# A change to a kernel

A Trainium2 kernel in raw Bass for eight cores. Each change is traced through the code before it is run; then its result is given, and at the end why.

## The inputs

From the reference program:

~~~python
D_MODEL = 1024
BATCH = 8
SEQ = 4096
DEPTH = 4
DEC_BATCH = 32
DEC_SEQ = 32
PAST_LEN = 4096
CHUNK = 64
N_MIXERS = 3
EXPAND = 2
D_INNER = EXPAND * D_MODEL
POOL_WINDOWS = (2, 4, 8, 16)
N_POOL_GROUPS = len(POOL_WINDOWS)
POOL_GROUP = D_INNER // N_POOL_GROUPS
POOL_HIST = max(POOL_WINDOWS) - 1
CONV_WIDTH = 31
CONV_HIST = CONV_WIDTH - 1
SGU_CHUNK = 128
SGU_HEADS = 4
SGU_HEAD_DIM = D_INNER // SGU_HEADS
RMS_EPS = 1e-6
LN_EPS = 1e-5
N_POOL = (DEPTH + 2) // 3
N_CONV = (DEPTH + 1) // 3
N_SGU = DEPTH // 3
kernel_name = 'hybrid_pool_conv_sgu_streaming_step'
def setup_inputs(seed: int = 0) -> dict:
    key = jax.random.key(seed)
    ks = jax.random.split(key, 24)
    nrm = jax.random.normal
    f32 = jnp.float32
    D, E = D_MODEL, D_INNER
    return {
        'x_prompt': nrm(ks[0], (BATCH, SEQ, D), f32),
        'x_sample': nrm(ks[1], (DEC_BATCH, DEC_SEQ, D), f32),
        'state_pool': nrm(ks[2], (N_POOL, DEC_BATCH, POOL_HIST, E), f32),
        'state_conv': 0.5 * nrm(ks[3], (N_CONV, DEC_BATCH, CONV_HIST, E), f32),
        'norm_g': 1.0 + 0.02 * nrm(ks[4], (DEPTH, D), f32),
        'pool_in_w': nrm(ks[5], (N_POOL, D, 2 * E), f32) * D ** -0.5,
        'pool_w': nrm(ks[6], (N_POOL, N_POOL_GROUPS, POOL_GROUP, POOL_GROUP), f32) * POOL_GROUP ** -0.5,
        'pool_scale': 1.0 + 0.02 * nrm(ks[7], (N_POOL, E), f32),
        'pool_out_w': nrm(ks[8], (N_POOL, E, D), f32) * E ** -0.5,
        'conv_in_w': nrm(ks[9], (N_CONV, D, 3 * E), f32) * D ** -0.5,
        'conv_w': nrm(ks[10], (N_CONV, CONV_WIDTH, E), f32) * CONV_WIDTH ** -0.5,
        'conv_b': 0.02 * nrm(ks[11], (N_CONV, E), f32),
        'conv_norm_g': 1.0 + 0.02 * nrm(ks[12], (N_CONV, E), f32),
        'conv_norm_b': 0.02 * nrm(ks[13], (N_CONV, E), f32),
        'conv_out_w': nrm(ks[14], (N_CONV, E, D), f32) * E ** -0.5,
        'sgu_in_w': nrm(ks[15], (N_SGU, D, 3 * E), f32) * D ** -0.5,
        'sgu_norm_g': 1.0 + 0.02 * nrm(ks[16], (N_SGU, E), f32),
        'sgu_norm_b': 0.02 * nrm(ks[17], (N_SGU, E), f32),
        'sgu_w': nrm(ks[18], (N_SGU, SGU_HEADS, SGU_CHUNK, SGU_CHUNK), f32) * SGU_CHUNK ** -0.5,
        'sgu_b': 1.0 + 0.02 * nrm(ks[19], (N_SGU, SGU_HEADS, SGU_CHUNK), f32),
        'sgu_out_w': nrm(ks[20], (N_SGU, E, D), f32) * E ** -0.5,
        'final_g': 1.0 + 0.02 * nrm(ks[21], (D,), f32),
    }
~~~

## The kernel

This version passes the check below. Parts that the changes do not touch are left out, as marked.

~~~python
import numpy as np
from contextlib import ExitStack
import concourse.bass as bass
import concourse.mybir as mybir
from concourse.bass_utils import run_bass_kernel_spmd
F32 = mybir.dt.float32
BF16 = mybir.dt.bfloat16
ALU = mybir.AluOpType
AF = mybir.ActivationFunctionType
D = 1024
E = 2048
SEQ = 4096
NCORE = 8
NSAMP = 4
SLEN = 32
NTOK = SEQ + NSAMP * SLEN
T = 384
NG = NTOK // T
LASTG = NG - 1
NTOT = 4 * NG
PROMPT_LAST = 256
RMS_EPS = 1e-6
LN_EPS = 1e-5
POOL_WINDOWS = (2, 4, 8, 16)
CPAD = 31
AGW = PROMPT_LAST + NSAMP * (CPAD + SLEN)
ASCW = CPAD + SEQ + NSAMP * (CPAD + SLEN)
ASW = AGW + 7
SEQN = 31 + T
SEGS = 31 + SLEN
SEQS0 = 31 + PROMPT_LAST
SEQSW = SEQS0 + NSAMP * SEGS
NRES = 16
NRING = 5
NSEQ = 3
NAGB = 3
NASH = 3
NWD = 3
NYM = 18
NBIG = 22
NXR = 5
NZP = 5
NGL = 2
NCAST = 8
NSTAGE = 3
NSTC = 4
P_NORMG = 0
P_FINALG = P_NORMG + 32
P_PSCALE = P_FINALG + 8
P_CONVW = P_PSCALE + 32
P_CONVB = P_CONVW + 512
P_CONVNG = P_CONVB + 16
P_CONVNB = P_CONVNG + 16
P_SGG = P_CONVNB + 16
P_SGB = P_SGG + 16
NPAR = P_SGB + 16
B_RATIO = 0
B_IDENT = B_RATIO + 64
NBC = B_IDENT + 32
B_BSB = NBC
B_MASK = B_BSB + 512
B_SGG = B_MASK + 128
B_SGB = B_SGG + 2048
NBCD = B_SGB + 2048
PIECE = 256
FIRST_RING = ((1, 4), (1, 5), (1, 6), (1, 7))
def chunk_names():
    out = []
    def pool(j):
        for gq in range(4):
            out.extend([("wg", j, gq), ("wt", j, gq, 0), ("wt", j, gq, 1)])
        out.extend(("pz", j, c) for c in range(8))
        out.extend(("po", j, m) for m in range(8))
        out.extend(("pu", j, c) for c in range(8))
# ... lines 75 to 85 left out
CHUNKS = chunk_names()
CHUNK = {name: i for i, name in enumerate(CHUNKS)}
NCH = len(CHUNKS)
STAGED = [c for gq in range(4) for c in (("wg", 0, gq), ("wt", 0, gq, 0), ("wt", 0, gq, 1))]
STAGED += [("pz", 0, c) for c in range(8)]
CASTS = [("po", 0, m) for m in range(8)]
# ... lines 92 to 97 left out
CASTNO = {name: i for i, name in enumerate(CASTS)}
def layer(n):
    return n // NG
def group(n):
    return n % NG
# ... lines 103 to 119 left out
RESIDENT = [
# ... lines 121 to 125 left out
def resident_before(l, name):
    return next(c for c in RESIDENT[l - 1] if resident_slot(c) == resident_slot(name))
def stages():
    def norm(n, part):
        if n >= NTOT:
            return
        if part == "sq":
            yield ("sq", n, 0)
            yield ("sq", n, 1)
        elif part == "ms":
            yield ("ms", n, 0)
            yield ("root", n, 0)
        else:
            yield ("h", n, part)
            if part == 1 and 0 < n < NTOT - 1 and layer(n - 1) != 1:
                yield ("xin", n + 1, 0)
    def outs(n, ms):
        for m in ms:
            yield ("out", n, m)
            yield ("add", n, m)
            if m > 0:
                yield ("store", n, m - 1)
# ... lines 148 to 180 left out
    def cast(n, i):
        for k in casts.get((layer(n), group(n), i), []):
            yield ("cast", n, k)
    def pool(n):
        l, g = layer(n), group(n)
        for ct in range(16):
# ... lines 187 to 194 left out
            if n == 0 and ct == 8:
                yield ("wm", 0, 0)
            first = 8 if n == 1 else 2
            late = range(2 * (ct - first) - 2, 2 * (ct - first)) if n > 0 and first < ct < first + 5 else ()
            yield ("sum", n, ct)
            for m in late[:1]:
                yield ("add", n - 1, m)
            if ct > 0:
                yield ("gate", n, ct - 1)
            elif g > 0:
                yield ("gate", n - 1, 15)
            for m in late[1:]:
                yield ("add", n - 1, m)
            yield ("diff", n, ct)
            for m in late:
                yield ("fin_sq" if l == 3 and g > 0 else "store", n - 1, m)
            yield from cast(n, ct)
            if n == LASTG and ct % 2 == 1:
                yield ("swap", n, ct // 2)
            if n > 0 and first <= ct < first + 4:
                yield ("out", n - 1, 2 * (ct - first))
                yield ("out", n - 1, 2 * (ct - first) + 1)
            if l == 3 and g > 0:
                if ct == 7:
                    yield ("fin_ms", n - 1, 0)
                    yield ("fin", n - 1, 0)
                if ct in (8, 9):
                    yield ("y", n - 1, ct - 8)
            if l == 3 and ct == 12 and g < LASTG:
                yield ("res", n, 0)
            if ct == 8:
                yield from norm(n + 1, "sq")
            if ct == 10:
                yield from norm(n + 1, "ms")
            if ct in (11, 12):
                yield from norm(n + 1, ct - 11)
            if g == LASTG and ct % 2 == 1:
                yield ("us", n, ct // 2)
        if g == LASTG:
            yield ("gate", n, 15)
    ZSTEP = {9: (0, 3), 10: (3, 6), 11: (6, 9), 12: (9, 12), 13: (12, 16)}
    CENTRE = {4: (0, 2), 5: (2, 7), 6: (7, 12), 7: (12, 16)}
    def behind(what, n, s, lag):
        m, ct = (n, s - lag) if s >= lag else (n - 1, s + 16 - lag)
        if layer(m) == 1:
            yield (what, m, ct)
    def normed(n, s):
        if layer(n) != 1:
            return
        if s == 4:
            yield ("mean", n, 0)
            yield ("mean_out", n, 0)
        if s in CENTRE:
            for j in range(*CENTRE[s]):
                yield ("centre", n, j)
                if j > 1:
                    yield ("sqsum", n, j - 1)
        if s == 7:
            yield ("sqsum", n, 15)
        if s == 8:
            yield ("var", n, 0)
            yield ("rstd", n, 0)
        if s in ZSTEP:
            for ct in range(*ZSTEP[s]):
                yield ("z", n, ct)
                yield ("swish", n, ct)
    def conv(n):
        g = group(n)
        for s in range(16):
            yield from behind("csum", n, s, 5)
            yield ("gl", n, s)
            yield ("a", n, s)
            yield from behind("taps", n, s, 4)
            yield from behind("wd", n, s, 1)
            yield from behind("get", n, s, 1)
            yield from normed(n - 1, s)
            yield from cast(n, s)
            if g == LASTG and s % 2 == 1:
                yield ("swap", n, s // 2)
            if 8 <= s < 12:
                yield ("sqs", n + 1, s - 8)
            if 9 <= s < 13:
                yield ("mss", n + 1, s - 9)
            if s == 12:
                yield ("root", n + 1, 0)
            if s in (14, 15):
                yield from norm(n + 1, s - 14)
            if s == 1 and g > 0:
                yield ("xin", n + 1, 0)
            if g == 0:
                if s == 0:
                    yield ("res", n - 1, 0)
                if s in (1, 2):
                    yield from outs(n - 1, range(4 * s - 4, 4 * s))
                if s == 3:
                    yield ("store", n - 1, 7)
            else:
                if s == 13:
                    yield ("res", n - 1, 0)
                if s == 15:
                    yield from outs(n - 1, (0, 1))
                if s < 3 and g > 1:
                    yield from outs(n - 2, (2 * s + 2, 2 * s + 3))
                if s == 3 and g > 1:
                    yield ("store", n - 2, 7)
    def conv_drain(n):
        for s in range(5):
            yield ("csum", n, 11 + s)
            if s == 4:
                yield ("vs", n + 1, 0)
            if s < 4:
                yield ("taps", n, 12 + s)
            if s == 0:
                yield ("wd", n, 15)
                yield ("get", n, 15)
            if s < 3:
                yield from outs(n - 1, (2 * s + 2, 2 * s + 3))
        yield ("store", n - 1, 7)
        yield ("mean", n, 0)
        yield ("mean_out", n, 0)
        yield ("vs", n + 1, 1)
        yield ("vn", n + 1, 0)
        for j in range(8):
            yield ("centre", n, j)
        for j in range(8):
            yield ("var16", n, j)
        for j in range(8, 16):
            yield ("centre", n, j)
        yield ("vs", n + 1, 2)
        yield ("vn", n + 1, 1)
        for j in range(8, 16):
            yield ("var16", n, j)
        yield ("rstd", n, 0)
        yield ("res", n, 0)
        for ct in range(16):
            yield ("z", n, ct)
            yield ("swish", n, ct)
        yield ("bias", n, 0)
    FOLDSTEP = {2: 0, 5: 1, 8: 2, 11: 3}
    def sgu(n):
        l, g = layer(n), group(n)
        if g == LASTG:
            yield ("stb", 1, 0)
        if g > 0:
# ... lines 339 to 343 left out
            yield ("vn", n, 1)
        yield from outs(n - 1, (0, 1))
        yield ("ss", n, 0)
        yield ("vn", n, 2)
        yield from outs(n - 1, (2, 3))
        yield ("ss", n, 1)
        yield from outs(n - 1, (4, 5))
        yield ("ss", n, 2)
        yield from outs(n - 1, (6, 7))
        for ct in range(16):
            yield ("z", n, ct)
            yield ("su", n, ct)
            if n == 2 * NG and ct == 0:
                yield ("xin", n + 1, 0)
            if g == LASTG and ct % 2 == 1:
                yield ("swap", n, (0, 2, 1, 3, 4, 6, 5, 7)[ct // 2])
            if ct == 0:
                yield ("store", n - 1, 7)
            if g == LASTG and ct < 8:
                yield ("affine", n, 2 * ct)
                yield ("affine", n, 2 * ct + 1)
# ... lines 365 to 369 left out
            if ct in (8, 9):
                yield from norm(n + 1, ct - 8)
            if g == LASTG and ct in FOLDSTEP:
                yield ("fold", 1, FOLDSTEP[ct])
    yield from start()
# ... lines 375 to 394 left out
def ring_chunks(what, n, i):
    if what == "fold":
        return [("wg", n, i), ("wt", n, i, 0), ("wt", n, i, 1)]
    if what == "out":
        return [(("po", 0, i), ("co", i), ("so", i), ("po", 1, i))[layer(n)]]
    if what == "z" and layer(n) == 1 and i % 2 == 0:
        return [("cz", i // 2)]
    if what == "z" and layer(n) == 2 and i % 2 == 0:
        return [("sz", i // 2)]
    if what == "us":
        return [("pu", 0 if layer(n) == 0 else 1, i)]
    return []
def ring_plan():
    order, place = [], {}
    for what, n, i in stages():
        for r, name in enumerate(ring_chunks(what, n, i)):
            place[(what, n, i, r)] = len(order)
            order.append(name)
    return order, place
class Marks:
    def __init__(self, known):
        self.known = known
        self.count = {}
        self.table = {}
    def up(self, name, *key):
        self.count[name] = self.count.get(name, 0) + 1
        self.table[key] = self.count[name]
        return 1
    def dma(self, name, *key):
        self.count[name] = self.count.get(name, 0) + 16
        self.table[key] = self.count[name]
        return 16
    def at(self, *key):
        return self.known[key] if self.known else 1
    def note(self, key, value):
        self.table[key] = value
class Waiter:
    def __init__(self, engine):
        self.engine = engine
        self.seen = {}
    def wait_ge(self, sem, value):
        if self.seen.get(id(sem), 0) < value:
            self.seen[id(sem)] = value
            self.engine.wait_ge(sem, value)
class Banks:
    def __init__(self):
        self.turn = 0
        self.holder = {}
    def next(self):
        b = self.turn
        self.turn = (b + 1) % 6
        return b
    def take(self, key, bank):
        before = self.holder.get(bank)
        self.holder[bank] = key
        return before
def emptied_by_act(key):
    if key[0] in ("v", "z", "gl", "vq", "vhist", "us", "ms", "fin", "mean", "var", "taps"):
        return True
    return key[0] == "ss" and key[-1] == 3
def build_once(known):
    nc = bass.Bass("TRN2", target_bir_lowering=False)
    C = Marks(known)
    ring_order, ring_place = ring_plan()
    def dram(name, shape, dt, kind):
        return nc.dram_tensor(name, shape, dt, kind=kind).ap()
# ... lines 461 to 475 left out
    def sb(name, shape, dt):
        return es.enter_context(nc.sbuf_tensor(name, shape, dt))
    def semaphore(name):
        return es.enter_context(nc.semaphore(name))
    ps = es.enter_context(nc.psum_tensor("ps", [128, 4096], F32))
# ... lines 481 to 484 left out
    ym = sb("ym", [128, NYM, T], BF16)
# ... lines 486 to 491 left out
    ones_e = sb("ones_e", [128, 128], BF16)
    ones_1 = sb("ones_1", [128, 128], BF16)
    epsb = sb("epsb", [128, 2], F32)
    RW = (212863 - 12 - (NRES + NRING) * 4096 - 12288 - 12352 - NYM * 768 - NXR * 1536 - 1536 - 32
          - (NPAR + NBC) * 4 - 2048 - 768 - 8) // 128 * 32
    R = sb("scratch", [128, RW], F32)
    RB = R[:, :].bitcast(BF16)
    def rf(off, n):
        assert off % 4 == 0 and off // 4 + n <= RW, (off, n, RW)
        return R[:, off // 4:off // 4 + n]
    def rb(off, n):
        assert off % 2 == 0 and off // 2 + n <= 2 * RW, (off, n, RW)
        return RB[:, off // 2:off // 2 + n]
# ... lines 505 to 508 left out
    rsl = rf(o_free, T)
# ... lines 510 to 519 left out
    o_sqs = o_cso + 1200 + NSTC * 496
    sqs = [rb(o_sqs + i * 768, T) for i in range(2)]
    sum16 = rb(o_sqs + 1536, T)
    cso = [rf(o_cso + i * 600, 150) for i in range(2)]
    stc = [rf(o_cso + 1200 + i * 496, NSAMP * CPAD) for i in range(NSTC)]
# ... lines 525 to 549 left out
    tile_full = semaphore("tile_full")
    act_done = semaphore("act_done")
    dve_done = semaphore("dve_done")
    pool_done = semaphore("pool_done")
    const_in = [semaphore("const_in%d" % i) for i in range(4)]
    stage_in = [semaphore("stage_in%d" % i) for i in range(NSTAGE)]
    ring_in = [semaphore("ring_in%d" % i) for i in range(NRING)]
    resident_in = [semaphore("resident_in%d" % i) for i in range(NRES)]
    x_in = [semaphore("x_in%d" % i) for i in range(2)]
    xr_in = [semaphore("xr_in%d" % i) for i in range(NXR)]
    x_out = [semaphore("x_out%d" % i) for i in range(NXR)]
    xr8_in = semaphore("xr8_in")
    y_out = semaphore("y_out")
    a_out = [semaphore("a_out%d" % i) for i in range(NAGB)]
    ash_in = [semaphore("ash_in%d" % i) for i in range(NASH)]
    pad_out = semaphore("pad_out")
    stconv_in = [semaphore("stconv_in%d" % i) for i in range(NSTC)]
    conv_state_out = [semaphore("conv_state_out%d" % i) for i in range(2)]
    pool_state_in = semaphore("pool_state_in")
    pool_state_out = semaphore("pool_state_out")
    bias_in = semaphore("bias_in")
    affine_in = semaphore("affine_in")
    vn_out = [semaphore("vn_out%d" % i) for i in range(2)]
    cast_done = [semaphore("cast_done%d" % i) for i in range(NCAST)]
    def hk(n, k, c0=0, w=T):
        o = ((n % 2) * 8 + k) * T + c0
        return hb[:, o:o + w]
    def ymt(n, ct):
        if layer(n) in (0, 3):
            return ym2[:, ct, :] if n % 2 else ym[:, ct, :]
        return ym[:, (NRES * n + ct) % NYM, :]
    def bigt(n, ct):
        return big[(16 * n + ct) % NBIG]
    def square32(n, ct):
        first = (NRES * n + 2 * (ct % 8)) % NYM
        return ym[:, first:first + 2, :].rearrange("p a t -> p (a t)").bitcast(F32)
    def bank(b, n, c0=0, p0=0, p1=128):
        return ps[p0:p1, b * 512 + c0:b * 512 + c0 + n]
    def bank_of(*key):
        return C.known[("bank",) + key] if C.known else 0
    def ring_slot(i):
        return NRES + i % NRING
    def gate_factor(n, ct):
        return zs[ct % 3] if layer(n) == 1 else zs[(16 * n + ct) % NZP]
    def glu_factor(ct):
        return zs[3 + ct % NGL]
    def x_source(l):
        return xT if l == 0 else xs[l - 1]
    def xr_slot(n, m):
        return (8 * n + m) % NXR
    def gate_done(n, ct):
        return ("ym", n, ct)
    blk = es.enter_context(nc.Block())
    @blk.tensor
    def _(e):
        pe = Waiter(e)
        B = Banks()
        def claim(key, b=None):
            b = B.next() if b is None else b
            C.note(("bank",) + key, b)
            old = B.take(key, b)
            if old is not None:
                if emptied_by_act(old):
                    pe.wait_ge(act_done, C.at("free", *old))
                else:
                    pe.wait_ge(dve_done, C.at("free", *old))
            return b
        def full(inst, *key):
            inst.then_inc(tile_full, C.up("tile_full", "full", *key))
        def ring_ready(i):
            if i < 12:
                pe.wait_ge(act_done, C.at("converted", i))
            else:
                pe.wait_ge(ring_in[i % NRING], C.at("ring_in", i))
        def ring_used(i):
            C.note(("ring_used", i), C.count["tile_full"])
        def resident_ready(name):
            if name[0] == "pv":
                pe.wait_ge(dve_done, C.at("free", "fold", name[1], name[2] // 2, 7))
            elif name[0] == "pz" and name[1] == 0:
                pe.wait_ge(act_done, C.at("converted", 12 + name[2]))
            else:
                pe.wait_ge(resident_in[resident_slot(name)], C.at("resident_in", name))
        def project(n, key, slot, m2):
            b = claim(key)
            for k in range(8):
                pe.wait_ge(dve_done, C.at("h", n, k))
                inst = e.matmul(bank(b, T), lhsT=slots[:, slot, k * 256 + m2 * 128:k * 256 + m2 * 128 + 128],
                                rhs=hk(n, k), start=(k == 0), stop=(k == 7))
            full(inst, *key)
            C.note(("h_last", n), C.count["tile_full"])
        def by_resident(n, key, name, m2):
            resident_ready(name)
            project(n, key, resident_slot(name), m2)
            C.note(("used", name), C.count["tile_full"])
        pe.wait_ge(pool_done, C.at("consts"))
        for what, n, i in stages():
            if what == "fold":
                first = ring_place[(what, n, i, 0)]
                sw, s0, s1 = (ring_slot(first + r) for r in range(3))
                ring_ready(first)
                pe.wait_ge(pool_state_in, C.at("pool_state_in", n))
                b = claim(("vhist", n, i))
                for et in range(4):
                    for kc in range(4):
# ... lines 655 to 673 left out
            elif what == "ms" or what == "fin_ms":
                key = ("ms", n) if what == "ms" else ("fin", n)
                b = claim(key, 7 if what == "ms" else 6)
                for k in range(8):
                    pe.wait_ge(act_done, C.at("sq" if what == "ms" else "fin_sq", n, k))
                    inst = e.matmul(bank(b, T), lhsT=ones_d[:, :], rhs=hk(n, k), start=(k == 0), stop=(k == 7))
                full(inst, *key)
            elif what == "mss":
                if i == 0:
                    claim(("ms", n), 7)
                for k in (2 * i, 2 * i + 1):
                    pe.wait_ge(act_done, C.at("sq", n, k))
                    inst = e.matmul(bank(7, T), lhsT=ones_d[:, :], rhs=sqs[k % 2], start=(k == 0), stop=(k == 7))
                full(inst, "ms_step", n, i)
                C.note(("full", "ms", n), C.count["tile_full"])
# ... lines 689 to 703 left out
            elif what == "us":
                r = ring_place[(what, n, i, 0)]
                ring_ready(r)
                key = (what, n, i)
                b = claim(key)
                for m2 in range(2):
                    for k in range(8):
# ... lines 711 to 717 left out
            elif what == "out":
                r = ring_place[(what, n, i, 0)]
                ring_ready(r)
                key = (what, n, i)
                b = claim(key)
                for k in range(16):
                    if layer(n) in (0, 3):
                        pe.wait_ge(dve_done, C.at(*gate_done(n, k)))
                    else:
                        pe.wait_ge(pool_done, C.at(*gate_done(n, k)))
                    inst = e.matmul(bank(b, T), lhsT=slots[:, ring_slot(r), k * 128:(k + 1) * 128],
                                    rhs=ymt(n, k), start=(k == 0), stop=(k == 15))
                full(inst, *key)
                ring_used(r)
            elif what == "taps":
                b2 = (16 * n + i) % NASH
                w2 = (16 * n + i) % NWD
                w = AGW if group(n) == LASTG else T
                key = (what, n, i)
                b = claim(key)
                pe.wait_ge(ash_in[b2], C.at("ash_in", n, i))
                pe.wait_ge(pool_done, C.at("wd", n, i))
                for k in range(8):
                    for gq in range(4):
                        inst = e.matmul(bank(b, w, 0, 32 * gq, 32 * gq + 32),
                                        lhsT=wdt[w2][:, (gq * 8 + k) * 32:(gq * 8 + k) * 32 + 32],
                                        rhs=ash[b2][:, gq, k:k + w], start=(k == 0), stop=(k == 7))
                full(inst, *key)
            elif what == "mean":
                claim(("mean", n), 6)
                pe.wait_ge(dve_done, C.at("csum", n, 15))
                full(e.matmul(bank(6, T), lhsT=ones_e[:, :], rhs=sum16, start=True, stop=True), "mean", n)
            elif what == "var":
                claim(("var", n), 7)
                pe.wait_ge(dve_done, C.at("sqsum", n, 15))
                full(e.matmul(bank(7, T), lhsT=ones_e[:, :], rhs=sum16, start=True, stop=True), "var", n)
            elif what == "var16":
                if i == 0:
                    claim(("var", n), 7)
                pe.wait_ge(act_done, C.at("square", n, i))
                full(e.matmul(bank(7, T), lhsT=ones_e[:, :], rhs=ymt(n, i), start=(i == 0), stop=(i == 15)), "var16", n, i)
                C.note(("full", "var", n), C.count["tile_full"])
            elif what == "vs":
                for q in range(4):
                    key = ("vq", n, i, q)
                    b = claim(key)
                    for c2 in range(2):
                        name = ("sv", 2 * q + c2)
                        resident_ready(name)
                        for k in range(8):
                            pe.wait_ge(dve_done, C.at("h", n, k))
                            inst = e.matmul(bank(b, 256, 256 * c2), lhsT=hk(n, k, 128 * i, 128),
                                            rhs=slots[:, resident_slot(name), k * 256:(k + 1) * 256],
                                            start=(k == 0), stop=(k == 7))
                    full(inst, *key)
                    C.note(("used", ("sv", 2 * q)), C.count["tile_full"])
                    C.note(("used", ("sv", 2 * q + 1)), C.count["tile_full"])
            elif what == "bias":
                key = (what, n)
                b = claim(key)
                pe.wait_ge(dve_done, C.at("wm"))
                for hd in range(4):
                    inst = e.matmul(bank(b, 128, 128 * hd), lhsT=ones_1[:, :], rhs=wm[:, 0, hd, :], start=True, stop=True)
                full(inst, *key)
            elif what == "ss":
                v = 1 if (group(n) == LASTG and i == 2) else 0
                for hd in range(4):
                    key = (what, n, i, hd)
                    b = claim(key)
                    pe.wait_ge(act_done, C.at("vn", n, i))
                    for m in range(4):
                        inst = e.matmul(bank(b, 128, 128 * m),
                                        lhsT=vnb[(3 * n + i) % 2][:, (4 * hd + m) * 128:(4 * hd + m + 1) * 128],
                                        rhs=wm[:, v, hd, :], start=True, stop=True)
                    full(inst, *key)
    def columns(n):
        return slice(group(n) * T, group(n) * T + T)
    def load_rows(eng, e, n):
        if n > 0:
            eng.wait_ge(dve_done, C.at("h", n - 1, 7))
        if layer(n) > 0:
            for m in range(8):
                eng.wait_ge(x_out[xr_slot(n - NG, m)], C.at("x_out", n - NG, m))
        for hf in range(2):
            e.dma_start(out=xin[:, 4 * hf:4 * hf + 4, :],
                        in_=x_source(layer(n))[4 * hf:4 * hf + 4, :, columns(n)].rearrange("k p t -> p k t")).then_inc(
                x_in[hf], 16)
    def by_sample(ap, off, width):
        return ap.rearrange("p (s f) -> p s f", f=SEGS)[:, :, off:off + width]
    def rows_written(eng, n, ct):
        if layer(n) in (0, 3):
            if n == 1:
                eng.wait_ge(act_done, C.at("converted", len(STAGED) - 1))
            elif n == 3 * NG:
                eng.wait_ge(vn_out[0], 16)
                eng.wait_ge(vn_out[1], 16)
            elif n > 1:
                eng.wait_ge(tile_full, C.at("full", "out", n - 2, 7))
        else:
            before = NRES * n + ct - NYM
            eng.wait_ge(tile_full, C.at("full", "out", max(before // 16, NG - 1), 7))
    def factor_read(eng, n, ct):
        if layer(n) == 1:
            if ct >= 3:
                eng.wait_ge(pool_done, C.at("ym", n, ct - 3))
            elif n > NG:
                eng.wait_ge(pool_done, C.at("ym", n - 1, 15 if ct == 0 else 12 + ct))
            else:
                eng.wait_ge(dve_done, C.at("ym", NG - 1, 15))
            return
        before = 16 * n + ct - NZP
        if before < 0:
            return
        if layer(n) == 2 and before < 32 * NG:
            eng.wait_ge(pool_done, C.at("ym", 2 * NG - 1, 15))
        elif before // 16 // NG in (0, 3):
            eng.wait_ge(dve_done, C.at("ym", before // 16, before % 16))
        else:
            eng.wait_ge(pool_done, C.at("ym", before // 16, before % 16))
    @blk.scalar
    def _(e):
        act = Waiter(e)
        def done(inst, *key):
            inst.then_inc(act_done, C.up("act_done", *key))
        fed = 12
        def load_ring(upto):
            nonlocal fed
            while fed < min(upto, len(ring_order)):
                name = ring_order[fed]
                k = CASTNO[name]
                act.wait_ge(cast_done[k % NCAST], C.at("cast", k))
                act.wait_ge(tile_full, C.at("ring_used", fed - NRING))
                s = fed % NRING
                e.dma_start(out=slots[:, ring_slot(fed), :], in_=wq[CHUNK[name]]).then_inc(
                    ring_in[s], C.dma(("ring_in", s), "ring_in", fed))
                fed += 1
        def load_resident(l, name):
            k = CASTNO[name]
            act.wait_ge(cast_done[k % NCAST], C.at("cast", k))
            act.wait_ge(tile_full, C.at("used", resident_before(l, name)))
            s = resident_slot(name)
            e.dma_start(out=slots[:, s, :], in_=wq[CHUNK[name]]).then_inc(
                resident_in[s], C.dma(("resident_in", s), "resident_in", name))
        act.wait_ge(pool_done, C.at("consts"))
        for what, n, i in stages():
# ... lines 863 to 871 left out
                act.wait_ge(tile_full, C.at("full", "vhist", n, i))
# ... lines 873 to 886 left out
                        act.wait_ge(tile_full, C.at("full", "fin", n - 2))
# ... lines 888 to 892 left out
                    act.wait_ge(tile_full, C.at("full", "ms_step", n, i - 1))
                elif n > NG + 1:
                    act.wait_ge(tile_full, C.at("full", "ms_step", n - 1, 3))
# ... lines 896 to 898 left out
                act.wait_ge(tile_full, C.at("full", "ms", n))
# ... lines 900 to 906 left out
                act.wait_ge(tile_full, C.at("full", *key))
# ... lines 908 to 937 left out
            elif what == "gl":
                act.wait_ge(tile_full, C.at("full", *key))
# ... lines 940 to 943 left out
                else:
                    act.wait_ge(dve_done, C.at("ym", NG - 1, 15))
                done(e.activation(out=glu_factor(i), in_=bank(bank_of(*key), T), func=AF.Tanh, scale=0.5), "free", *key)
            elif what == "z":
                act.wait_ge(tile_full, C.at("full", *key))
# ... lines 949 to 951 left out
                act.wait_ge(tile_full, C.at("full", *key))
# ... lines 953 to 957 left out
            elif what == "fin_sq":
                act.wait_ge(dve_done, C.at("free", "out", n, i))
                act.wait_ge(tile_full, C.at("h_last", n))
                done(e.activation(out=hk(n, i), in_=xr8[:, i, :], func=AF.Square), "fin_sq", n, i)
            elif what == "fin":
                act.wait_ge(tile_full, C.at("full", "fin", n))
# ... lines 964 to 968 left out
            elif what == "taps":
                act.wait_ge(tile_full, C.at("full", *key))
                before = 16 * n + i - NBIG
                if before >= 16 * NG:
                    act.wait_ge(pool_done, C.at("ym", before // 16, before % 16))
                else:
                    act.wait_ge(pool_state_out, C.at("pool_state_out", 0))
                    act.wait_ge(dve_done, C.at("ym", NG - 1, 15))
                b, pc = bank_of(*key), P_CONVB + i
                np_ = T if g != LASTG else PROMPT_LAST
                inst = e.activation(out=bigt(n, i)[:, 0:np_], in_=bank(b, np_), func=AF.Identity,
                                    bias=par[:, pc:pc + 1], scale=1.0)
                if g == LASTG:
                    inst = e.activation(out=bigt(n, i)[:, PROMPT_LAST:T].rearrange("p (s f) -> p s f", f=SLEN),
                                        in_=by_sample(bank(b, NSAMP * SEGS, PROMPT_LAST), CPAD, SLEN), func=AF.Identity,
                                        bias=par[:, pc:pc + 1], scale=1.0)
                done(inst, "free", *key)
            elif what == "mean_out":
                act.wait_ge(tile_full, C.at("full", "mean", n))
                if n > NG:
                    act.wait_ge(dve_done, C.at("centred", n - 1, 15))
                done(e.activation(out=meanb, in_=bank(6, T), func=AF.Copy), "free", "mean", n)
            elif what == "centre":
                act.wait_ge(dve_done, C.at("centred", n, i))
                if g == LASTG:
                    rows_written(act, n, i)
                    dst = ymt(n, i)
                elif i == 0:
                    if n > NG:
                        act.wait_ge(dve_done, C.at("scaled", n - 1, 15))
                    dst = rsl
                else:
                    rows_written(act, n, 2 * (i % 8) + 1)
                    if i > 8:
                        act.wait_ge(dve_done, C.at("sqsum", n, i - 8))
                    dst = square32(n, i)
                done(e.activation(out=dst, in_=bigt(n, i), func=AF.Square), "square", n, i)
            elif what == "rstd":
                act.wait_ge(tile_full, C.at("full", "var", n))
                if n > NG:
                    act.wait_ge(dve_done, C.at("scaled", n - 1, 15))
                done(e.activation(out=rsl, in_=bank(7, T), func=AF.Ln, bias=epsb[:, 1:2], scale=1.0), "free", "var", n)
                act.wait_ge(act_done, C.at("free", "var", n))
                done(e.activation(out=rsl, in_=rsl, func=AF.Exp, scale=-0.5), "rsl", n)
            elif what == "swish":
                act.wait_ge(dve_done, C.at("scaled", n, i))
                done(e.activation(out=bigt(n, i), in_=bigt(n, i), func=AF.Silu, bias=par[:, P_CONVNB + i:P_CONVNB + i + 1],
                                  scale=par[:, P_CONVNG + i:P_CONVNG + i + 1]), "swish", n, i)
            elif what == "vs":
                t = (3 * n + i) % 2
                if n == 2 * NG and i < 2:
                    act.wait_ge(tile_full, C.at("full", "taps", n - 1, 15))
                    for q in range(2):
                        act.wait_ge(conv_state_out[q], C.at("conv_state_out", 14 + q))
                for q in range(4):
                    act.wait_ge(tile_full, C.at("full", "vq", n, i, q))
                    if i >= 2 or n > 2 * NG:
                        before = 3 * n + i - 2
# ... lines 1027 to 1030 left out
            elif what == "vn":
# ... lines 1032 to 1041 left out
                    act.wait_ge(tile_full, C.at("full", "ss", before // 3, before % 3, 3))
                done(e.activation(out=vnb[t], in_=vraw[t], func=AF.Identity, bias=mv[t][:, 4:5], scale=mv[t][:, 3:4]),
                     "vn", n, i)
                if g == LASTG and i > 0:
                    act.wait_ge(act_done, C.at("vn", n, i))
                    done(e.activation(out=vraw[t], in_=vraw[t], func=AF.Identity, bias=mv[t][:, 4:5], scale=mv[t][:, 3:4]),
                         "vn32", i)
            elif what == "ss":
                key = (what, n, i, 3)
                act.wait_ge(tile_full, C.at("full", *key))
                if n > 2 * NG:
                    act.wait_ge(pool_done, C.at("ym", n - 1, 15))
                else:
                    act.wait_ge(pool_done, C.at("ym", 2 * NG - 1, 15))
                b = bank_of(*key)
                for m in range(4):
# ... lines 1058 to 1079 left out
    def _(e):
        dve = Waiter(e)
        def done(inst, *key):
            inst.then_inc(dve_done, C.up("dve_done", *key))
        for what, n, i in stages():
# ... lines 1085 to 1105 left out
                    dve.wait_ge(tile_full, C.at("full", *key))
# ... lines 1107 to 1162 left out
            elif what == "gate":
                dve.wait_ge(dve_done, C.at("d", n, i))
                dve.wait_ge(act_done, C.at("free", "z", n, i))
                rows_written(dve, n, i)
                if i < 4:
                    scale = psh[:, 4 * (l // 3) + i:4 * (l // 3) + i + 1]
                else:
                    scale = par[:, P_PSCALE + (l // 3) * 16 + i:P_PSCALE + (l // 3) * 16 + i + 1]
                done(e.scalar_tensor_tensor(out=ymt(n, i), in0=d_buf[i % 2][:, :], scalar=scale,
                                            in1=gate_factor(n, i), op0=ALU.mult, op1=ALU.mult), "ym", n, i)
            elif what == "add":
                key = ("out", n, i)
                dve.wait_ge(tile_full, C.at("full", *key))
                if l == 3:
                    dve.wait_ge(xr8_in, C.at("xr8_in", n))
                    dst = xr8[:, i, :]
                else:
                    s = xr_slot(n, i)
                    dve.wait_ge(xr_in[s], C.at("xr_in", n, i))
                    dst = xr[:, s, :]
                done(e.tensor_tensor(out=dst, in0=bank(bank_of(*key), T), in1=dst, op=ALU.add), "free", *key)
            elif what == "y":
                dve.wait_ge(act_done, C.at("rsf", n))
# ... lines 1186 to 1189 left out
            elif what == "a":
                dve.wait_ge(tile_full, C.at("full", *key))
# ... lines 1192 to 1196 left out
                b, t = bank_of(*key), glu_factor(i)
                if g != LASTG:
                    done(e.scalar_tensor_tensor(out=agb[q][:, 0:T], in0=t, scalar=1.0, in1=bank(b, T),
                                                op0=ALU.add, op1=ALU.mult), "free", *key)
                else:
                    e.scalar_tensor_tensor(out=agb[q][:, 0:PROMPT_LAST], in0=t[:, 0:PROMPT_LAST], scalar=1.0,
                                           in1=bank(b, PROMPT_LAST), op0=ALU.add, op1=ALU.mult)
                    e.scalar_tensor_tensor(out=by_sample(agb[q][:, PROMPT_LAST:AGW], CPAD, SLEN),
                                           in0=t[:, PROMPT_LAST:T].rearrange("p (s f) -> p s f", f=SLEN), scalar=1.0,
                                           in1=bank(b, NSAMP * SLEN, PROMPT_LAST).rearrange("p (s f) -> p s f", f=SLEN),
                                           op0=ALU.add, op1=ALU.mult)
                    dve.wait_ge(stconv_in[i % NSTC], C.at("stconv_in", i))
                    e.tensor_scalar(out=by_sample(agb[q][:, PROMPT_LAST:AGW], 0, CPAD),
                                    in0=stc[i % NSTC].rearrange("p (s f) -> p s f", f=CPAD), scalar1=2.0, scalar2=None,
                                    op0=ALU.mult)
                    if i >= 2:
                        dve.wait_ge(conv_state_out[i % 2], C.at("conv_state_out", i - 2))
                    c32 = cso[i % 2].rearrange("p (s f) -> p s f", f=30)
                    o_t = o_zs + (3 + i % NGL) * 1536 + 4 * (PROMPT_LAST - 30)
                    done(e.scalar_tensor_tensor(out=c32, in0=rf(o_t, 160).rearrange("p (s f) -> p s f", f=32)[:, :, 0:30],
                                                scalar=1.0,
                                                in1=bank(b, 160, PROMPT_LAST - 30).rearrange("p (s f) -> p s f",
                                                                                            f=32)[:, :, 0:30],
                                                op0=ALU.add, op1=ALU.mult), "cso2", i)
                    dve.wait_ge(dve_done, C.at("cso2", i))
                    done(e.tensor_scalar(out=cso[i % 2], in0=cso[i % 2], scalar1=0.5, scalar2=None, op0=ALU.mult),
                         "free", *key)
            elif what == "csum" and i > 0:
                if i == 1:
                    dve.wait_ge(act_done, C.at("free", "taps", n, 0))
                    if n > NG:
                        dve.wait_ge(dve_done, C.at("csum", n - 1, 15))
                else:
                    dve.wait_ge(dve_done, C.at("csum", n, i - 1))
                dve.wait_ge(act_done, C.at("free", "taps", n, i))
                if i == 15 and n > NG:
                    dve.wait_ge(tile_full, C.at("full", "var", n - 1))
                done(e.tensor_tensor(out=sum16 if i == 15 else csum, in0=bigt(n, 0) if i == 1 else csum,
                                     in1=bigt(n, i), op=ALU.add), "csum", n, i)
            elif what == "centre":
                dve.wait_ge(act_done, C.at("free", "mean", n))
                dve.wait_ge(act_done, C.at("free", "taps", n, i))
                done(e.tensor_tensor(out=bigt(n, i), in0=bigt(n, i), in1=meanb, op=ALU.subtract), "centred", n, i)
            elif what == "sqsum":
                dve.wait_ge(act_done, C.at("square", n, i))
                if i > 1:
                    dve.wait_ge(dve_done, C.at("sqsum", n, i - 1))
                if i == 15:
                    dve.wait_ge(tile_full, C.at("full", "mean", n))
                done(e.tensor_tensor(out=sum16 if i == 15 else rsl, in0=rsl, in1=square32(n, i), op=ALU.add),
                     "sqsum", n, i)
            elif what == "swish":
                dve.wait_ge(act_done, C.at("rsl", n))
                done(e.tensor_tensor(out=bigt(n, i), in0=bigt(n, i), in1=rsl, op=ALU.mult), "scaled", n, i)
            elif what == "vs":
                t = (3 * n + i) % 2
                before = 3 * n + i - 2
                for q in range(4):
                    dve.wait_ge(act_done, C.at("free", "vq", n, i, q))
                    done(e.bn_stats(out=bst[t][:, 6 * q:6 * q + 6], in_=vraw[t][:, 512 * q:512 * q + 512]), "bst", n, i, q)
                dve.wait_ge(dve_done, C.at("bst", n, i, 3))
                if before >= 6 * NG:
                    dve.wait_ge(act_done, C.at("vn", before // 3, before % 3))
                done(e.bn_aggr(out=mv[t][:, 0:2], in_=bst[t][:, 0:24]), "stats", n, i)
            elif what == "vn":
                t = (3 * n + i) % 2
                dve.wait_ge(act_done, C.at("vrstd", n, i))
                done(e.scalar_tensor_tensor(out=mv[t][:, 4:5], in0=mv[t][:, 0:1], scalar=-1.0, in1=mv[t][:, 3:4],
                                            op0=ALU.mult, op1=ALU.mult), "vnmr", n, i)
            elif what == "bias":
                dve.wait_ge(tile_full, C.at("full", "bias", n))
                dve.wait_ge(bias_in, 16)
                dve.wait_ge(pool_done, C.at("ym", 2 * NG - 1, 15))
                b = bank_of("bias", n)
                for c in range(16):
                    hd = c // 4
                    inst = e.scalar_tensor_tensor(out=bt[:, c, :], in0=bank(b, 128, 128 * hd),
                                                  scalar=par[:, P_SGB + c:P_SGB + c + 1],
                                                  in1=bsb[:, 128 * hd:128 * hd + 128], op0=ALU.mult, op1=ALU.add)
                done(inst, "free", "bias", n)
            elif what == "ss":
                dve.wait_ge(dve_done, C.at("free", "bias", 2 * NG - 1))
                dve.wait_ge(pool_done, C.at("ym", n - 1, 15))
                for hd in range(3):
                    key = (what, n, i, hd)
                    dve.wait_ge(tile_full, C.at("full", *key))
                    b = bank_of(*key)
                    for m in range(4):
                        c = 4 * hd + m
                        if g == LASTG and i == 2:
                            inst = e.scalar_tensor_tensor(
                                out=spat[:, c, 256:384].rearrange("p (s f) -> p s f", f=SLEN),
                                in0=bank(b, 128, 128 * m).rearrange("p (s f) -> p s f", f=SLEN),
                                scalar=par[:, P_SGG + c:P_SGG + c + 1],
                                in1=bt[:, c, 0:SLEN].unsqueeze(1).broadcast_to([128, NSAMP, SLEN]),
                                op0=ALU.mult, op1=ALU.add)
                        else:
                            inst = e.scalar_tensor_tensor(out=spat[:, c, 128 * i:128 * i + 128], in0=bank(b, 128, 128 * m),
                                                          scalar=par[:, P_SGG + c:P_SGG + c + 1], in1=bt[:, c, :],
                                                          op0=ALU.mult, op1=ALU.add)
                    done(inst, "free", *key)
            elif what == "su":
                dve.wait_ge(tile_full, C.at("full", *key))
# ... lines 1300 to 1302 left out
            elif what == "affine":
# ... lines 1304 to 1308 left out
                dve.wait_ge(dve_done, C.at("affine1", i))
                done(e.tensor_tensor(out=piece, in0=piece, in1=gb[:, 1, :], op=ALU.add), "affine2", i)
    @blk.gpsimd
    def _(e):
        pool = Waiter(e)
        def done(inst, *key):
            inst.then_inc(pool_done, C.up("pool_done", *key))
        e.memset(ones_d[:, :], 1.0 / D)
        e.memset(ones_e[:, :], 1.0 / E)
        e.memset(ones_1[:, :], 1.0)
        e.memset(epsb[:, 0:1], RMS_EPS)
        e.memset(epsb[:, 1:2], LN_EPS)
        done(e.memset(pad_src, 0.0), "consts")
        for what, n, i in stages():
# ... lines 1323 to 1325 left out
            elif what == "hist":
                if n == 1:
                    pool.wait_ge(pool_done, C.at("ym", 3 * NG - 1, 15))
                for q in range(NSEQ):
                    e.memset(seq[q][:, 0:31], 0.0)
# ... lines 1331 to 1338 left out
                    pool.wait_ge(tile_full, C.at("full", "taps", before // 16, before % 16))
                else:
                    pool.wait_ge(tile_full, C.at("full", "a", NG, 0))
# ... lines 1342 to 1348 left out
            elif what == "swish":
                pool.wait_ge(act_done, C.at("swish", n, i))
                pool.wait_ge(tile_full, C.at("full", "var", n))
                done(e.tensor_tensor(out=ymt(n, i), in0=bigt(n, i), in1=gate_factor(n, i), op=ALU.mult), "ym", n, i)
            elif what == "ss":
# ... lines 1354 to 1369 left out
                done(e.tensor_tensor(out=ymt(n, i), in0=spat[:, i, :], in1=gate_factor(n, i), op=ALU.mult), "ym", n, i)
            elif what == "cast":
# ... lines 1372 to 1374 left out
                elif l == 0:
                    pool.wait_ge(dve_done, C.at("ym", n, (i - 8) % 5 * 3 + 2))
                if i >= NCAST:
                    pool.wait_ge(cast_done[i % NCAST], C.at("cast", i - NCAST))
# ... lines 1379 to 1381 left out
    def _(e):
        sp = Waiter(e)
        def load_residual(n, m):
            s = xr_slot(n, m)
            before = 8 * n + m - NXR
            if before >= 0:
                sp.wait_ge(x_out[s], C.at("x_out", before // 8, before % 8))
            else:
                sp.wait_ge(dve_done, C.at("wm"))
            e.dma_start(out=xr[:, s, :], in_=x_source(layer(n))[m, :, columns(n)]).then_inc(
                xr_in[s], C.dma(("xr_in", s), "xr_in", n, m))
        for what, n, i in stages():
# ... lines 1394 to 1463 left out
                    sp.wait_ge(tile_full, C.at("full", "taps", before // 16, before % 16))
# ... lines 1465 to 1469 left out
            elif what == "swish" and n == 2 * NG - 1 and i == 15:
                sp.wait_ge(dve_done, C.at("scaled", n, 15))
                e.dma_start(out=bsb, in_=bcin[:, B_BSB:B_BSB + 512]).then_inc(bias_in, 16)
            elif what == "affine":
# ... lines 1474 to 1491 left out
def build_program():
    nc, table = build_once(None)
    return build_once(table)[0]
def _in_chunk(Wm, col0):
    blk = Wm[:, col0:col0 + 256].reshape(8, 128, 256).transpose(1, 0, 2)
    return np.ascontiguousarray(blk).reshape(128, 2048)
def _out_chunk(Wm, m):
    blk = Wm[:, m * 128:(m + 1) * 128].reshape(16, 128, 128).transpose(1, 0, 2)
    return np.ascontiguousarray(blk).reshape(128, 2048)
def _grp_chunk(Wg):
    blk = Wg.reshape(4, 128, 512).transpose(1, 0, 2)
    return np.ascontiguousarray(blk).reshape(128, 2048)
def _turned_chunk(Wm, gq, half):
    blk = Wm[512 * half:512 * half + 512, 512 * gq:512 * gq + 512].T.reshape(4, 128, 512).transpose(1, 0, 2)
    return np.ascontiguousarray(blk).reshape(128, 2048)
# ... lines 1507 to 1509 left out
        kind, at = name[0], name[1:]
# ... lines 1511 to 1520 left out
        elif kind in ("ca", "cg", "cz"):
# ... lines 1522 to 1524 left out
        elif kind in ("su", "sv", "sz"):
# ... lines 1526 to 1530 left out
def _colvec(v, nt):
    return np.asarray(v, np.float32).reshape(nt, 128).T
_PROG = {}
def kernel(x_prompt, x_sample, state_pool, state_conv, norm_g, pool_in_w, pool_w, pool_scale, pool_out_w,
# ... lines 1535 to 1562 left out
    bcin[:, B_IDENT:B_IDENT + 32] = np.tile(0.5 * np.eye(32, dtype=np.float32), (4, 1))
# ... lines 1564 to 1584 left out
    R = res.results
# ... lines 1586 to 1610 left out
~~~

## The check

Each version is built for the chip and then run in the instruction-level simulator with its race detector on. The run must end, and the outputs must be finite and agree with the reference within bounds. A version can fail by a data race, a semaphore race, a deadlock, NaN or inf, wrong values, a read of memory that it has not written, or a refusal by the build. The simulator fills memory that was never written with NaN and refuses most reads of bytes that still belong to an earlier tile.

## Change 1, to the kernel above

~~~diff
--- before.py
+++ after.py
@@ -232,8 +232,8 @@
                 yield ("us", n, ct // 2)
         if g == LASTG:
             yield ("gate", n, 15)
-    ZSTEP = {9: (0, 3), 10: (3, 6), 11: (6, 9), 12: (9, 12), 13: (12, 16)}
-    CENTRE = {4: (0, 2), 5: (2, 7), 6: (7, 12), 7: (12, 16)}
+    ZSTEP = {10: (0, 4), 11: (4, 7), 12: (7, 10), 13: (10, 13), 14: (13, 16)}
+    CENTRE = {4: (0, 3), 5: (3, 6), 6: (6, 9), 7: (9, 12), 8: (12, 16)}
     def behind(what, n, s, lag):
         m, ct = (n, s - lag) if s >= lag else (n - 1, s + 16 - lag)
         if layer(m) == 1:
@@ -249,9 +249,9 @@
                 yield ("centre", n, j)
                 if j > 1:
                     yield ("sqsum", n, j - 1)
-        if s == 7:
+        if s == 8:
             yield ("sqsum", n, 15)
-        if s == 8:
+        if s == 9:
             yield ("var", n, 0)
             yield ("rstd", n, 0)
         if s in ZSTEP:
@@ -271,11 +271,11 @@
             yield from cast(n, s)
             if g == LASTG and s % 2 == 1:
                 yield ("swap", n, s // 2)
-            if 8 <= s < 12:
-                yield ("sqs", n + 1, s - 8)
             if 9 <= s < 13:
-                yield ("mss", n + 1, s - 9)
-            if s == 12:
+                yield ("sqs", n + 1, s - 9)
+            if 10 <= s < 14:
+                yield ("mss", n + 1, s - 10)
+            if s == 13:
                 yield ("root", n + 1, 0)
             if s in (14, 15):
                 yield from norm(n + 1, s - 14)
@@ -291,11 +291,9 @@
             else:
                 if s == 13:
                     yield ("res", n - 1, 0)
-                if s == 15:
-                    yield from outs(n - 1, (0, 1))
-                if s < 3 and g > 1:
-                    yield from outs(n - 2, (2 * s + 2, 2 * s + 3))
-                if s == 3 and g > 1:
+                if s < 4 and g > 1:
+                    yield from outs(n - 2, (2 * s, 2 * s + 1))
+                if s == 4 and g > 1:
                     yield ("store", n - 2, 7)
     def conv_drain(n):
         for s in range(5):
@@ -307,8 +305,8 @@
             if s == 0:
                 yield ("wd", n, 15)
                 yield ("get", n, 15)
-            if s < 3:
-                yield from outs(n - 1, (2 * s + 2, 2 * s + 3))
+            if s < 4:
+                yield from outs(n - 1, (2 * s, 2 * s + 1))
         yield ("store", n - 1, 7)
         yield ("mean", n, 0)
         yield ("mean_out", n, 0)
~~~

### Trace

1. The hunks, in order.
- Hunk 1: `ZSTEP` starts at step 10 instead of 9 and ends at 14 instead of 13. `CENTRE` spreads over steps 4 to 8. This touches `bigt`, `zs`, `ym`, `rsl`, the ring slots and the six turning banks.
- Hunk 2: `sqsum 15` moves from step 7 to 8, and `var`/`rstd` from 8 to 9 (bank 7, `sum16`, `rsl`).
- Hunk 3: `sqs`, `mss` and `root` each move one step later (`sqs` buffers, bank 7).
- Hunk 4: the outs of a conv group leave step 15. All eight now sit in steps 0 to 3 of the conv call two groups later, with the last store at step 4 (`xr`, ring slots, banks).
- Hunk 5: `conv_drain` issues all eight outs of `n - 1` in its steps 0 to 3.

2. Hunk 1, `CENTRE`. The ranges (0,3), (3,6), (6,9), (9,12), (12,16) cover 0 to 15 once. Each `centre j` with j > 1 is followed by `sqsum j-1`, so 1 to 14 are issued, and step 8 gives `sqsum 15` after `centre 15`. For i = 9, ACT waits `C.at("sqsum", n, i - 8)`, which is `sqsum 1`, issued after `centre 2` at step 4. The order holds.

3. Do the square rows overwrite `ym` rows that an out still reads? `centre(n, 1)` calls `rows_written(act, n, 3)`: before = 16n + 3 - 18 = 16(n-1) + 1, so it waits for out(n-1, 7). These centres run in conv(n+1) from step 4. The new outs of conv(n+1) are those of n-1, and out(n-1, 7) comes at step 3, ahead of them. That wait can be met.

4. Hunk 1, `ZSTEP`: (0,4), (4,7), (7,10), (10,13), (13,16) cover 0 to 15 once. Per ct the chain is: PE projects z; ACT does z; DVE scales `bigt(n, i)` in the swish stage; ACT applies Silu to `bigt(n, i)` and counts "swish"; Pool multiplies `bigt(n, i)` into `ymt(n, i)` and counts "ym". Pool is therefore the last reader of `bigt(n, i)`.

5. Who overwrites `bigt`? It has NBIG = 22 slots with index (16n + ct) % 22, and the writer is ACT in the taps stage. Its guard reads: `before = 16 * n + i - NBIG`, `if before >= 16 * NG:`, `act.wait_ge(pool_done, C.at("ym", before // 16, before % 16))`. For i < 6, before is 16(n-2) + 10 + i, a row of group n-2. For i = 6, before is 16n - 16, which is row 0 of group n-1. For i = 11 it is row 5 of n-1.

6. When do those taps run? `yield from behind("taps", n, s, 4)` gives taps(n, s-4) in conv(n) for s >= 4. So taps(n, 6) is at s = 10, taps(n, 7) at 11, taps(n, 11) at 15. Within a step the order is csum, gl, a, taps, wd, get, and only then `yield from normed(n - 1, s)`, which holds z and swish of n-1.

7. Does the producer of ym(n-1, 0) come ahead of taps(n, 6)? With the old table, swish(n-1, 0..2) was at step 9, so taps(n, 6) at step 10 waited on something one step back. Rows 3 to 5 at step 10 served taps(n, 9) at step 13 in the same way. With the new table, swish(n-1, 0) is at step 10, in `normed`, after taps(n, 6) of the same step.

8. Concrete trip. NTOK = 4096 + 128 = 4224, and NG = 4224 / 384 = 11. Conv groups are n = 11 to 21. In conv(11), i = 6 gives before = 176 + 6 - 22 = 160, below 16·NG = 176, so the other branch is taken and nothing changes. In conv(12), s = 10: i = 6, before = 192 + 6 - 22 = 176, which is not below 176. ACT waits `pool_done` for ("ym", 11, 0).

9. What raises `pool_done` to that value? Pool's swish stage for (11, 0) first runs `pool.wait_ge(act_done, C.at("swish", 11, 0))`. That increment is on ACT's own Silu for (11, 0), emitted in normed(11, 10), later in ACT's stream than the waiting taps. The counts come from `Marks.up`, one running number per engine, and Pool's stream has its wait for swish(11, 0) in front of the ym instruction. Later Pool work cannot fill the count, because Pool stops at that wait.

10. Could ACT pass the wait by some other route? `Waiter` drops a wait only if an equal or larger value was already waited for on the same semaphore; passing such a wait earlier would need the same count and stall there instead. The stage list is walked in the same order by ACT and Pool, and each engine has one instruction stream. The Trainium skill's overview gives each engine its own program counter and sequencer, meeting others only through semaphores, so an unmet wait in front of ACT's taps holds back the Silu behind it. The cycle is ACT taps(12, 6), Pool ym(11, 0), ACT swish(11, 0). It closes on every schedule.

11. Is the wait emitted on the final build? `build_once(None)` uses the placeholder 1, and the second build uses the recorded table, where ("ym", 11, 0) has its real count. Nothing printed checks for cycles, so this is met as a stop in the run.

12. Hunk 2. `var` claims bank 7 after the previous `ms`, whose free is counted at an earlier `root`. `sqsum 15` writes `sum16` after `full mean`, and `var` waits for it. No fault here.

13. Hunk 3. The relative order of `sqs`, `mss` and `root` is unchanged. `mss` still claims bank 7 after `rstd` of the same conv call, since step 10 follows step 9. `h(n+1)` at step 14 now falls in the same step as the last z(n-1), and both use the same half of `hb`. The z stages precede it in stage order; the DVE wait for `h` is in left-out lines, so that point stays open.

14. Hunks 4 and 5. For g = 2 the call gives outs(n-2) = group 11 in full. For the last group, n = 21, conv gives outs(19) and the drain gives outs(20). Every out appears once, and the ring order remains z chunks, then out chunks 0 to 7. The lines of `res` are left out, but its place ahead of the adds stands.

15. Weighing: the delayed z and swish break the `bigt` recycling distance of 22 rows. This fault is certain and comes at conv(12), step 10, ahead of the first point where h(n+1) could race with z, which is step 14 of the same call. The forecast is a hang, with ACT waiting on Pool for a product whose input ACT itself has yet to issue.

Verdict before the run: it deadlocks (chance of passing: 3 in 100).

### Result

The version deadlocked.

~~~text
DeadlockException: Deadlock detected!
simulate(): machine quiescent with 5 timeline(s) still parked — deadlock:
  Core 0: ACT waits for PL, PL waits for ACT.
  Core 0: ACT is stuck at I-34023 (EventSemaphore, just before kernel.py:977): pool_done (Sem103) is 28 and must be >= 29. PL I-47146 (TensorTensor, kernel.py:1350) would add 1, but comes 1 instruction after I-47145, where PL is stuck; 535 more instructions would add to it.
  Core 0: PL is stuck at I-47145 (EventSemaphore, just before kernel.py:1350): act_done (Sem101) is 888 and must be >= 891. ACT I-34024 (Activation, kernel.py:977) would add 1, but comes 1 instruction after I-34023, where ACT is stuck; 2372 more instructions would add to it.
  Core 0: DVE is stuck at I-41541 (EventSemaphore, just before kernel.py:1232): act_done (Sem101) is 888 and must be >= 889. ACT I-34024 (Activation, kernel.py:977) would add 1, but comes 1 instruction after I-34023, where ACT is stuck; 2372 more instructions would add to it.
  Core 0: PE is stuck at I-6829 (EventSemaphore, just before kernel.py:635): act_done (Sem101) is 888 and must be >= 889. ACT I-34024 (Activation, kernel.py:977) would add 1, but comes 1 instruction after I-34023, where ACT is stuck; 2372 more instructions would add to it.
  Core 0: SP is stuck at I-49011 (EventSemaphore, just before kernel.py:1450): dve_done (Sem102) is 808 and must be >= 810. DVE I-41542 (TensorTensor, kernel.py:1232) would add 1, but comes 1 instruction after I-41541, where DVE is stuck; 2414 more instructions would add to it.
~~~

## Trying a fix

Steps 7 to 9 found it: ACT parks before taps(12, 6) at line 977, `pool_done` 28 of 29; PL parks at line 1350, `act_done` 888 of 891. The new `ZSTEP` line sets it off; only row 0 must return to step 9, behind `rstd`.

~~~diff
--- before.py
+++ after.py
@@ -233,5 +233,5 @@
         if g == LASTG:
             yield ("gate", n, 15)
-    ZSTEP = {10: (0, 4), 11: (4, 7), 12: (7, 10), 13: (10, 13), 14: (13, 16)}
+    ZSTEP = {9: (0, 1), 10: (1, 4), 11: (4, 7), 12: (7, 10), 13: (10, 13), 14: (13, 16)}
     CENTRE = {4: (0, 3), 5: (3, 6), 6: (6, 9), 7: (9, 12), 8: (12, 16)}
     def behind(what, n, s, lag):
~~~

taps(n, i) from i = 6 on needs row i - 6 of the previous group issued before step i + 4, so row ct may come no later than step ct + 9. Row 0 now sits at 9, row 1 at 10, and the others are early enough. Ring order is unchanged. The risk left is `h` of n + 1 at step 14 behind z of n - 1 in the same step, whose guard is left out; stage order favours it. Chance of passing: 82 in 100.

The patched version passed the check.

The run confirms that bringing row 0 back to step 9 suffices, and that the remaining overlap at step 14 passes (the patched version was not run on a chip). The patch cures the fault and leaves the wait in place. It gives up the later step for row 0, whose z now follows `rstd` in the same step. The other hunks passed together, so none is proven alone.

## Why change 1 failed

The rule that decides the case comes from the code and the Trainium skill's overview: each engine has one instruction stream and meets others only through semaphores, so a wait must not need work that the same engine issues later. The wait itself stands in the passing kernel and was protected by its table, whose `9: (0, 3)` issued row 0 a step before the taps. A chip would hang too (not run).

The trace in hindsight. Step 7 is loose in one sentence: taps(n, 9) at step 13 needs row 3 alone, issued three steps earlier in the old table, while rows 4 and 5 serve taps(n, 10) and taps(n, 11). Steps 6 to 9 decided it, and they hold apart from that sentence. Only row 0 was late; taps(12, 7) falls at step 11, after rows 0 to 3. Step 13's doubt, `h(n+1)` in the same step as the last z, could not be settled by the first run, which stopped at step 10. The patched version keeps that overlap and passed, so it is no fault under this check; the guard itself is in left-out lines. Step 14's claim about the place of `res` holds from the printed stage list, which has `yield ("res", n - 1, 0)` at step 13, ahead of the adds in the next call; only what `res` does is in left-out lines.

To carry over. When a stage is moved later in a schedule shared by engines with one instruction stream each, compute for every recycled slot which row the refilling stage waits for, and check that the same engine issues that row's producer earlier in its own stream.
